# A change to a kernel

A Trainium2 kernel in Tile for eight cores. Each change is traced through the code before it is run; then its result is given, and at the end why.

## The inputs

From the reference program:

~~~python
D_MODEL = 1024
BATCH = 1
SEQ = 1024
DEPTH = 1
GRID_W = 64
CTX_LEN = 256
D_A = D_MODEL
SGU_GROUPS = 8
SGU_GROUP_DIM = D_A // SGU_GROUPS
SGU_CHUNK = 128
D_B = D_MODEL
HGRN_HEAD_DIM = 128
HGRN_HEADS = D_B // HGRN_HEAD_DIM
HGRN_CHUNK = 64
D_FF = 2816
CONV_W = 3
N_MOD = 6
RMS_EPS = 1e-6
LN_EPS = 1e-5
IN_SPLITS = (D_B, 2 * D_B, 3 * D_B, 4 * D_B, 4 * D_B + D_A, 4 * D_B + 2 * D_A, 5 * D_B + 2 * D_A, 5 * D_B + 2 * D_A + D_MODEL)
D_IN = 5 * D_B + 2 * D_A + 2 * D_MODEL
kernel_name = 'hybrid_sgu_hgrn2_convffn_prefix_dit'
_first_inputs = setup_float32
_narrow_inputs = setup_float32
~~~

The reference program's inputs, by name, type and shape, before any split over the cores:

~~~text
x: bfloat16 [1, 1024, 1024]
c: bfloat16 [1, 1024]
ctx: bfloat16 [1, 256, 1024]
c_ctx: bfloat16 [1024]
ada_w: bfloat16 [1, 1024, 6144]
ada_b: bfloat16 [1, 6144]
norm1_w: bfloat16 [1, 1024]
w_in: bfloat16 [1, 1024, 9216]
sgu_ln_w: bfloat16 [1, 1024]
sgu_ln_b: bfloat16 [1, 1024]
sgu_w: bfloat16 [1, 8, 128, 128]
sgu_b: bfloat16 [1, 8, 128]
hgrn_lower_bounds: bfloat16 [1, 2048]
hgrn_norm_w: bfloat16 [1, 128]
w_branch_a: bfloat16 [1, 1024, 1024]
w_branch_b: bfloat16 [1, 1024, 1024]
w_out: bfloat16 [1, 1024, 1024]
norm2_w: bfloat16 [1, 1024]
ffn_w_up: bfloat16 [1, 1024, 5632]
ffn_conv_w: bfloat16 [1, 3, 3, 2816]
ffn_conv_b: bfloat16 [1, 2816]
ffn_w_down: bfloat16 [1, 2816, 1024]
final_norm_w: bfloat16 [1024]
~~~

## The kernel

This version passes the check below. Parts that the changes do not touch are left out, as marked.

~~~python
import concourse.bass as bass
import concourse.tile as tile
from concourse import mybir
BF = mybir.dt.bfloat16
F32 = mybir.dt.float32
U16 = mybir.dt.uint16
ALU = mybir.AluOpType
ACT = mybir.ActivationFunctionType
AX = mybir.AxisListType
ALL8 = ("core_a", "core_b", "hbm")
GROUPS = [list(range(8))]
D = 1024
# ... lines 13 to 33 left out
class Kern:
# ... lines 35 to 48 left out
    def rsqrt(self, out, in_, scale, eps, n, tag):
        nc = self.nc
        nc.vector.tensor_scalar(out, in_, scale, eps, op0=ALU.mult, op1=ALU.add)
        nc.gpsimd.tensor_tensor(out, out, self.mhalf[:, 0:n], op=ALU.pow)
    def run(self):
# ... lines 54 to 61 left out
        ident = p0.tile([128, 128], BF, name="ident")
        pair = p0.tile([128, 128], F32, name="pair")
        self.mhalf = p0.tile([128, 16], F32, name="mhalf")
        s_g = p0.tile([128, 8, 2, 128], BF, name="s_g")
# ... lines 66 to 71 left out
        vT = p0.tile([128, 66], F32, name="vT")
# ... lines 73 to 89 left out
        x1 = p0.tile([128, D], BF, name="x1")
        sw = p0.tile([128, 128], BF, name="sw")
        lnb = p0.tile([128, 128], BF, name="lnb")
        bsb = p0.tile([128, 128], BF, name="bsb")
# ... lines 94 to 96 left out
        g.memset(ident[:], 1.0)
        g.affine_select(out=ident[:], in_=ident[:], compare_op=ALU.is_equal, fill=0.0, base=0, pattern=[[-1, 128]], channel_multiplier=1)
        with tc.sbuf_pool(name="p1", bufs=1) as p1:
            self.p1 = p1
            self.hT = p1.tile([128, 8, 1280], BF, name="hT", tag="hT")
            self.win = p1.tile([128, 9, 8, 128], BF, name="win", tag="win")
# ... lines 103 to 106 left out
            for d in "fb":
                self.X[d] = (p1.tile([128, 1024], F32, name="sg" + d, tag="sg" + d), p1.tile([128, 1024], BF, name="k" + d, tag="k" + d))
            with tc.psum_pool(name="ps1", bufs=1) as ps:
                self.ps = ps
                self.prologue()
                with tc.sbuf_pool(name="p1b", bufs=1, reuse_waits="tile") as pb:
                    self.pb = pb
                    self.mixer()
            with tc.sbuf_pool(name="p3", bufs=1, reuse_waits="tile") as p3:
                self.p3 = p3
# ... lines 117 to 120 left out
    def prologue(self):
        tc, nc, ins, ps = self.tc, self.nc, self.ins, self.ps
        sp, ac = nc.sync, nc.scalar
        V, S, G, T = nc.vector, nc.scalar, nc.gpsimd, nc.tensor
        with tc.sbuf_pool(name="p1a", bufs=1) as pa:
# ... lines 126 to 133 left out
            def ldw(part):
                sp.dma_start(out=self.win[:, part, :, :], in_=wv[:, :, bass.ds(pid * 128 + part * 1024, 128)])
# ... lines 136 to 152 left out
            wm = ps.tile([128, 128], F32, name="wm", tag="tp", bufs=2)
            for _ in range(6):
                T.matmul(wm[:], self.ident[:], self.ident[:], start=True, stop=True)
            mp = ps.tile([128, 16, 2], F32, name="mp", tag="mm", bufs=4)
            for j in range(16):
                T.matmul(mp[:, j, :], ada[:, j * 128 : j * 128 + 128], sc[:], start=True, stop=True)
            for _ in range(30):
                T.matmul(wm[:], self.ident[:], self.ident[:], start=True, stop=True)
            V.tensor_copy(self.modp1[:], mp[:])
            self.allgather(self.modr1[:], self.modp1[:].rearrange("p a b -> p (a b)"), "R p f -> S p R f", "mod1")
# ... lines 163 to 170 left out
            for part in (3, 5, 4, 8, 6, 7):
                ldw(part)
# ... lines 173 to 189 left out
            def trans(o, grp, k):
                for i, t in enumerate(grp):
                    T.transpose(o[:, i * 128 : i * 128 + 128], xt[:, t, k * 128 : k * 128 + 128], self.ident[:])
                return o
            def evac(tp, grp, k, vec, act):
                n = len(grp) * 128
                o = self.hT[:, k, grp[0] * 128 : grp[0] * 128 + n]
                if not act:
                    V.tensor_scalar(o, tp, self.a1[:, k, vec : vec + 1], sh1[:, k, vec : vec + 1], op0=ALU.mult, op1=ALU.add)
                else:
                    S.activation(o, tp, ACT.Identity, bias=sh1[:, k, vec : vec + 1], scale=self.a1[:, k, vec : vec + 1])
# ... lines 201 to 204 left out
            h0, h1, hc = [0, 1, 2, 3], [4, 5, 6, 7], [8, 9]
# ... lines 206 to 208 left out
            sq(2, "a")
            sq(3, "v")
            rs(2)
            norm(0)
            norm(1)
            norm(2)
            norm(3)
            for a in range(4):
                for b in range(4):
                    G.tensor_copy(self.pair[a * 32 : a * 32 + 32, b * 32 : b * 32 + 32], self.ident[a * 32 : a * 32 + 32, a * 32 : a * 32 + 32])
            vp = ps.tile([128, 66], BF, name="vp", tag="tp", bufs=2)
            T.transpose(vp[:], vr[:], self.ident[0:66, 0:66])
            V.tensor_copy(self.vT[:], vp[:])
            o0 = sum([bank("mm", 4) for _ in range(4)], [])
            t0 = [trans(o0[k], h0, k) for k in range(8)]
            V.tensor_reduce(self.mod1[:].rearrange("p a b -> p (a b)"), self.modr1[:].rearrange("p r f -> p f r"), axis=AX.X, op=ALU.add)
            bia = self.vT[:, 16:32].unsqueeze(2).to_broadcast([128, 16, 2])
# ... lines 226 to 233 stand in the diff
            rs(4)
            sq(6, "a")
            sq(7, "v")
# ... lines 237 to 243 stand in the diff
            self.q0 = self.projT(0, 0)
            sq(8, "a")
            sq(9, "v")
            rs(8)
# ... lines 248 to 274 stand in the diff
        sp, V, T = nc.sync, nc.vector, nc.tensor
        mq = ps.tile([128, 32, 2], F32, name="mq", tag="tp", bufs=2)
        for j in range(32):
            T.matmul(mq[:, j, :], self.ada1[:, j * 128 : j * 128 + 128], self.sc[:], start=True, stop=True)
        V.tensor_copy(self.modp2[:], mq[:])
        self.allgather(self.modr2[:], self.modp2[:].rearrange("p a b -> p (a b)"), "R p f -> S p R f", "mod2")
        sp.dma_start(out=self.scr2[:], in_=self.modp2[0:1, 0, :])
        pid = self.pid
        sp.dma_start(out=self.sw[:], in_=ins["sgu_w"][0, 0])
        sp.dma_start(out=self.lnb[:], in_=ins["sgu_ln_b"][0].partition_broadcast(128))
        sp.dma_start(out=self.bsb[:], in_=ins["sgu_b"][0, 0].partition_broadcast(128))
        for h in range(2):
            sp.dma_start(out=self.xown[h * 64 : h * 64 + 64, :], in_=ins["x"][0, bass.ds(pid * 64 + h * 512, 64), :])
        for c in range(4):
            sp.dma_start(out=self.fw[c * 32 : c * 32 + 32, :], in_=ins["final_norm_w"][c * 256 : c * 256 + 256].partition_broadcast(32))
        for w, name in ((self.wa, "w_branch_a"), (self.wb, "w_branch_b")):
            wvv = ins[name][0].rearrange("(k p) c -> p k c", p=128)
            for q in range(4):
                sp.dma_start(out=w[:, 2 * q : 2 * q + 2, :], in_=wvv[:, 2 * q : 2 * q + 2, :])
    def early(self, d, h):
        S = self.nc.scalar
        p = getattr(self, d + str(h))
# ... lines 297 to 307 stand in the diff
        hT, win = self.hT, self.win
        V, S, G, T = nc.vector, nc.scalar, nc.gpsimd, nc.tensor
        mrst = pb.tile([128, 8, 128], BF, name="mrst")
        G.memset(mrst[:], 1.0)
        G.memset(mrst[:, :, 0:1], 0.0)
        XG, CG = {}, {}
        for d in "fb":
            XG[d] = pb.tile([128, 1025], F32, name="g" + d, tag="g" + d)
            G.memset(XG[d][:, 0:1], 0.0)
            CG[d] = pb.tile([128, 257], F32, name="cg" + d)
            G.memset(CG[d][:, (256 if d == "f" else 0) :][:, 0:1], 1.0)
        o128 = pb.tile([128, 128], BF, name="o128")
        G.memset(o128[:], 1.0 / 128.0)
        QA = {}
        for d in "fb":
            QA[d] = pb.tile([128, 8, 4, 128], BF, name="Q" + d)
            for j in range(4):
# ... lines 325 to 327 left out
        mf = pb.tile([128, 128], BF, name="mf")
        mb = pb.tile([128, 128], BF, name="mb")
        for name, m, sgn in (("f", mf, 1), ("b", mb, -1)):
# ... lines 331 to 333 left out
        for d in "fb":
            A[d] = pb.tile([128, 8, 128], BF, name="A" + d)
            G.memset(A[d][:], 0.0)
        zer = pb.tile([128, 512], BF, name="zer")
        G.memset(zer[:], 0.0)
        X, CK = self.X, {}
        for d in "fb":
            CK[d] = pb.tile([128, 256], BF, name="ck" + d)
        for d in "fb":
            S.activation(XG[d][:, 1:], X[d][0][:], ACT.Ln)
        sq1 = pb.tile([128, 512], BF, name="sq1", tag="sq", bufs=2)
        S.activation(sq1[:], self.q1[:], ACT.Sigmoid)
        for d, part in (("f", 1), ("b", 2)):
            p = ps.tile([128, 256], F32, name="pc", tag="mm", bufs=4)
            for k in range(8):
                T.matmul(p[:], win[:, part, k, :], hT[:, k, 1024:1280], start=(k == 0), stop=(k == 7))
# ... lines 350 to 356 stand in the diff
        def scan(d):
            b = p1.tile([128, 8, 4, 32], F32, name="b" + d, tag="b" + d)
            bf_ = b[:].rearrange("p n j t -> p (n j t)")
            if d == "f":
                V.tensor_tensor_scan(bf_, mr, XG[d][:, 1:1025], 0.0, op0=ALU.mult, op1=ALU.add)
            else:
                V.tensor_tensor_scan(bf_, XG[d][:, 0:1024], mr, 0.0, op0=ALU.add, op1=ALU.mult)
            Bx[d] = b
        def refs(d):
            g, b = XG[d], Bx[d]
            fwd = d == "f"
            rc = 15 if fwd else 16
            ref = pb.tile([128, 8, 4], F32, name="ref" + d)
            tmp = pb.tile([128, 8, 18], F32, name="tmp" + d)
            exs = pb.tile([128, 8, 18], F32, name="exs" + d)
            exb = pb.tile([128, 8, 16], BF, name="exb" + d)
# ... lines 373 to 378 left out
            else:
                gl = g[:, 1:1025].rearrange("p (n t) -> p n t", n=8)[:, :, 127:128]
                V.tensor_copy(tmp[:, :, 0:4], ref[:])
                V.tensor_tensor(tmp[:, :, 4:5], b[:, :, 3, 31:32], gl, op=ALU.add)
                V.tensor_tensor(tmp[:, :, 5:6], tmp[:, :, 4:5], ref[:, :, 3:4], op=ALU.subtract)
            vers = []
            off = 6
            for j in ((0, 1, 2) if fwd else (1, 2, 3)):
                blk = (j + 1, 4) if fwd else (0, j)
                n_ = blk[1] - blk[0]
                rj = ref[:, :, j : j + 1].to_broadcast([128, 8, n_])
                ri = ref[:, :, blk[0] : blk[1]]
                if fwd:
                    V.tensor_tensor(tmp[:, :, off : off + n_], ri, rj, op=ALU.subtract)
                else:
                    V.tensor_tensor(tmp[:, :, off : off + n_], rj, ri, op=ALU.subtract)
                vers.append((j, blk, off))
                off += n_
            (V if fwd else G).tensor_tensor(b[:], b[:], ref[:].unsqueeze(3).to_broadcast([128, 8, 4, 32]), op=ALU.subtract)
# ... lines 398 to 417 stand in the diff
            for k in range(8):
                T.matmul(p[:], hT[:, k, t * 128 : t * 128 + 128], win[:, 3, k, :], start=(k == 0), stop=(k == 7))
            S.copy(ivt[:, t, 0, :], p[:])
        def pvi(t):
            p = ps.tile([128, 2, 128], F32, name="pvi", tag="mm", bufs=4)
            for k in range(8):
                T.matmul(p[:], hT[:, k, t * 128 : t * 128 + 128], win[:, 3:6:2, k, :], start=(k == 0), stop=(k == 7))
            return p
        def exps(d):
            b, r = Bx[d], R[d]
            bf_ = b[:].rearrange("p n j t -> p (n j t)")
            sgn = 1.0 if d == "f" else -1.0
            S.activation(r["exs"][:, :, 0:12], r["tmp"][:, :, 0:12], ACT.Exp)
            r["eQ"] = p1.tile([128, 1024], BF, name="eQ" + d, tag="sg" + d)
            r["K1"] = pb.tile([128, 1024], BF, name="K1" + d)
            r["K2"] = pb.tile([128, 2, 1024], BF, name="K2" + d, tag="g" + d)
            S.activation(r["K1"][:], bf_, ACT.Exp, scale=-sgn)
            S.activation(r["eQ"][:], bf_, ACT.Exp, scale=sgn)
        def keys(d):
            r = R[d]
# ... lines 438 to 441 left out
        def queries(d):
            r = R[d]
            Q = QA[d]
            dg = Q[:].rearrange("p n j (i t) -> p n (j i) t", i=4)[:, :, 0:16:5, :]
            V.tensor_tensor(dg, r["eQ"][:].rearrange("p (n j t) -> p n j t", n=8, j=4), q[:].rearrange("p (n j t) -> p n j t", n=8, j=4), op=ALU.mult)
            for j, blk, off in r["vers"]:
                n_ = blk[1] - blk[0]
                V.tensor_tensor(
                    Q[:, :, j, blk[0] * 32 : blk[1] * 32].rearrange("p n (i t) -> p n i t", t=32),
                    Q[:].rearrange("p n j (i t) -> p n (j i) t", i=4)[:, :, blk[0] * 5 : (blk[1] - 1) * 5 + 1 : 5, :],
                    r["exb"][:, :, off : off + n_].unsqueeze(3).to_broadcast([128, 8, n_, 32]),
                    op=ALU.mult,
                )
            r["Q"] = Q
        exps("f")
        pv = [pvi(t) for t in range(4)]
        keys("f")
# ... lines 459 to 469 stand in the diff
        def pog2(h, p, sq):
            V.scalar_tensor_tensor(sog[:, h * 512 : h * 512 + 512], sq[:], 1.0, p[:], op0=ALU.add, op1=ALU.mult)
        def pgate(gi, h):
            p = self.projT(7 + gi, h)
            S.activation(self.s_g[:, :, gi, h * 64 : h * 64 + 64], p[:].rearrange("p (j t) -> p j t", j=8), ACT.Tanh, scale=0.5)
        def k2t(d):
            tp = ps.tile([128, 1024], BF, name="k2tp", tag="tp", bufs=2)
            for n in range(8):
                T.transpose(tp[:, n * 128 : n * 128 + 128], R[d]["K2"][:, 0, n * 128 : n * 128 + 128], self.ident[:])
            S.copy(R[d]["K2"][:, 1, :], tp[:])
# ... lines 480 to 492 stand in the diff
        sog = pb.tile([128, 1024], BF, name="sog")
        KT, S0 = {}, {}
        def cstate(d):
            tp = ps.tile([128, 256], BF, name="ctp", tag="tp", bufs=2)
            for j in range(2):
                T.transpose(tp[:, j * 128 : j * 128 + 128], CE[d][:, j * 128 : j * 128 + 128], self.ident[:])
            KT[d] = pb.tile([128, 256], BF, name="ckt" + d)
            S.copy(KT[d][:], tp[:])
        def cstate2(d):
# ... lines 502 to 508 stand in the diff
            for t in rng:
                for k in range(8):
# ... lines 511 to 550 stand in the diff
            wu = p1.tile([128, 8, FS], BF, name="wup%d" % w, tag="b" + "fb"[w])
            nc.sync.dma_start(out=wu[:], in_=wuv[:, :, bass.ds(self.pid * FS + w * DFF, FS)])
            self.wup.append(wu)
        ORD = {"f": list(range(8)), "b": list(range(7, -1, -1))}
        Sst = dict(S0)
        KV = {}
        def kv(d, j, tag, bufs):
            KV[d, j] = ps.tile([128, 4, 128], F32, name="kvp", tag=tag, bufs=bufs)
            for jj in range(j, min(j + 4, 7)):
                m_ = ORD[d][jj]
                T.matmul(KV[d, j][:, jj % 4, :], R[d]["kt"][:, m_ * 128 : m_ * 128 + 128], ivt[:, m_, 0, :], start=True, stop=True)
        op = ps.tile([128, 8, 128], F32, name="op", tag="oo", bufs=1)
        def step(d, j):
            r, n = R[d], ORD[d][j]
            sbf = pb.tile([128, 128], BF, name="sbf" + d, tag="sbf" + d, bufs=8)
            if d == "f":
                G.tensor_scalar(sbf[:], Sst[d][:], r["exs"][:, n, 5:6], None, op0=ALU.mult)
            else:
# ... lines 569 to 575 stand in the diff
        orr = pb.tile([128, 8], F32, name="orr")
        on = p1.tile([128, 8, 128], BF, name="on", tag="sgb")
        mu = pb.tile([128, 8], F32, name="mu")
        var = pb.tile([128, 8], F32, name="var")
        rs = pb.tile([128, 8], F32, name="rs")
        vn = p1.tile([128, 8, 128], BF, name="vn", tag="kf")
        osq = p1.tile([128, 8, 128], BF, name="osq", tag="sgf")
        def hsl(a, h):
            if h == 0:
                return a[:, 2:6].unsqueeze(1)
            return a[:].rearrange("p (x y) t -> p x y t", y=2)[:, 0:4:3]
        def hsm(a, h):
            return a[:, 2:6].unsqueeze(1) if h == 0 else a[:].rearrange("p (x y) -> p x y", y=2)[:, 0:4:3]
        def osquare(h):
            S.activation(hsl(osq, h), hsl(op, h), ACT.Square)
        def osum(h):
            V.tensor_reduce(hsm(os_, h), hsl(osq, h), axis=AX.X, op=ALU.add)
            V.tensor_scalar(hsm(orr, h), hsm(os_, h), 1.0 / 128.0, 1e-6, op0=ALU.mult, op1=ALU.add)
            G.tensor_tensor(hsm(orr, h), hsm(orr, h), hsm(self.mhalf[:, 0:8], h), op=ALU.pow)
        def onorm(h):
            sc_ = hsm(orr, h).unsqueeze(3)
            V.tensor_tensor(hsl(on, h), hsl(op, h), sc_.to_broadcast(list(hsl(on, h).shape)), op=ALU.mult)
        def vnorm(rng):
            for t in rng:
                V.tensor_scalar(vn[:, t, :], gv[:, t, :], mu[:, t : t + 1], rs[:, t : t + 1], op0=ALU.subtract, op1=ALU.mult)
        NS = ((2, 3, 4, 5), (0, 1, 6, 7))
        def oT(h):
            tp = ps.tile([128, 512], BF, name="otp", tag="tp", bufs=2)
            for i, n in enumerate(NS[h]):
                T.transpose(tp[:, i * 128 : i * 128 + 128], on[:, n, :], self.ident[:])
            return tp
        def yb(h, tp):
            for i in range(2):
                n = NS[h][2 * i]
                hh, j0 = n // 4, n % 4 * 2
                V.scalar_tensor_tensor(
                    self.s_b[:, j0 : j0 + 4, hh * 64 : hh * 64 + 64],
                    tp[:, i * 256 : i * 256 + 256].rearrange("p (j t) -> p j t", j=4),
                    self.vT[:, 65:66],
                    sog[:, n * 128 : n * 128 + 256].rearrange("p (j t) -> p j t", j=4),
                    op0=ALU.mult,
                    op1=ALU.mult,
                )
        def mix(gq):
            mx = ps.tile([128, 4, 128], F32, name="mx", tag="mm", bufs=4)
            for i in range(4):
                T.matmul(mx[:, i, :], vn[:, gq * 4 + i, :], swT[:], start=True, stop=True)
            return mx
        def yaf(gq, mx):
            ya = pb.tile([128, 4, 128], BF, name="ya", tag="sq", bufs=2)
            V.scalar_tensor_tensor(ya[:], mx[:], self.vT[:, 64:65], addT[:].unsqueeze(1).to_broadcast([128, 4, 128]), op0=ALU.mult, op1=ALU.add)
            V.tensor_tensor(self.s_a[:, :, gq * 64 : gq * 64 + 64], ya[:].rearrange("p n t -> p (n t)").rearrange("p (j t) -> p j t", j=8), gu[:, gq * 512 : gq * 512 + 512].rearrange("p (j t) -> p j t", j=8), op=ALU.mult)
        for hh in range(2):
            T.matmul(op[:, hh * 4 : hh * 4 + 4, :].rearrange("p n t -> p (n t)"), self.ident[:], zer[:], start=True, stop=False, skip_group_check=True)
        def local(d):
            for n in range(8):
# ... lines 632 to 676 stand in the diff
        V.scalar_tensor_tensor(self.a2[:], self.mod2[:, 16:24, 0], 1.0, self.vT[:, 8:16], op0=ALU.add, op1=ALU.mult)
# ... lines 678 to 688 stand in the diff
        V.scalar_tensor_tensor(var[:], sts[:, :, 1], 1.0 / D, var[:], op0=ALU.mult, op1=ALU.subtract)
# ... lines 690 to 696 stand in the diff
        mx1 = mix(1)
        yaf(0, mx0)
        yaf(1, mx1)
        self.alltoall(self.r_a[:], self.s_a[:], "R p S f -> S p R f", "a2a_a")
        gp2 = ps.tile([128, 2, 128], F32, name="gp2", tag="mm", bufs=4)
        for i in range(2):
            for c in range(4):
                T.matmul(gp2[c * 32 : c * 32 + 32, i, :], self.gbf[:, 1, c * 2 + i : c * 2 + i + 1].to_broadcast([128, 32]), self.ident[:], start=True, stop=True, tile_position=(0, c * 32))
        S.copy(self.g2r[:], gp2[:].rearrange("p a b -> p (a b)"))
    def merge(self):
        tc, nc, ins, ps, p3, p1 = self.tc, self.nc, self.ins, self.ps, self.p3, self.p1
        V, S, G, T = nc.vector, nc.scalar, nc.gpsimd, nc.tensor
        pid = self.pid
        wup = self.wup
        wdA = p1.tile([128, 5, 2, D], BF, name="wdA", tag="hT")
        wdW = p1.tile([128, 4, 2, D], BF, name="wdW", tag="win")
        wdC = self.wa[:].rearrange("p (i u) c -> p i u c", u=2)
        cw = p3.tile([10, FS], BF, name="cw")
# ... lines 715 to 728 left out
        self.apad = apad = p3.tile([128, 3, 18, 66], BF, name="apad")
# ... lines 730 to 732 left out
        for h in range(2):
            sg = p3.tile([128, 8, 3, 64], BF, name="sg%d" % h)
            G.memset(sg[96:128, :, 2, :], 0.0)
            self.sg.append(sg)
        cwT = p3.tile([128, 3, 10], F32, name="cwT")
        V.memset(cwT[:], 0.0)
        ubs = p3.tile([128, 6], F32, name="ubs")
        V.memset(ubs[:], 0.0)
        self.PT = (0, 1, 2, 3)
        diag = p3.tile([128, 3, len(self.PT), 128], BF, name="diag")
        self.diag, self.cwT, self.ubs = diag, cwT, ubs
        mT = p1.tile([128, 8, 128], BF, name="mT", tag="kb")
        ta = p3.tile([128, 8, 128], BF, name="ta")
        tb = p3.tile([128, 8, 128], BF, name="tb")
        def branch(gi, hh):
            w, r, dst = ((self.wa, self.r_a, ta), (self.wb, self.r_b, tb))[gi]
            zp = ps.tile([128, 4, 128], F32, name="zp", tag="mm", bufs=4)
            for i in range(4):
                m = hh * 4 + i
                for k in range(8):
                    mm = T.matmul(zp[:, i, :], w[:, k, m * 128 : m * 128 + 128], r[:, k, :], start=(k == 0), stop=(k == 7))
                    if gi == 1 and hh == 0 and i == 0 and k == 0:
                        load_down(range(9), mm)
            s = slice(hh * 4, hh * 4 + 4)
            V.scalar_tensor_tensor(dst[:, s, :], self.r_g[:, s, gi, :], 1.0, zp[:], op0=ALU.add, op1=ALU.mult)
        def msum(hh):
            s = slice(hh * 4, hh * 4 + 4)
            V.tensor_tensor(mT[:, s, :], ta[:, s, :], tb[:, s, :], op=ALU.add)
        xp = [ps.tile([128, 512], F32, name="xp%d" % c, tag="dp", bufs=2) for c in range(2)]
        for c in range(2):
            T.matmul(xp[c][:], self.ident[:], self.xown[:, c * 512 : c * 512 + 512], start=True, stop=False)
# ... lines 764 to 770 left out
        cp = ps.tile([128, 3, 10], BF, name="cp", tag="tp", bufs=1)
        for t, (o, n) in enumerate(FT):
            T.transpose(cp[0:n, t, :], cw[:, o : o + n], self.ident[0:10, 0:10])
# ... lines 774 to 776 left out
        for w in range(2):
            for t, (o, n) in enumerate(FT):
# ... lines 779 to 793 left out
        for t in range(3):
            for i, j in enumerate(self.PT):
                G.tensor_scalar(diag[:, t, i, :], self.ident[:], cwT[:, t, j : j + 1], None, op0=ALU.mult)
# ... lines 797 to 800 left out
        ss = p3.tile([128, 2], F32, name="ss2")
        jk = p3.tile([128, 512], BF, name="jk2")
        for c in range(2):
            S.activation(jk[:], xp[c][:], ACT.Square, accum_out=ss[:, c : c + 1])
        r2 = p3.tile([128, 1], F32, name="r2")
        V.tensor_tensor(r2[:], ss[:, 0:1], ss[:, 1:2], op=ALU.add)
# ... lines 807 to 809 left out
        S.activation(h2[:, 512:1024], xp[1][:], ACT.Copy, scale=r2[:])
        tps = []
        for kh in range(2):
            tp = ps.tile([128, 4, 128], BF, name="h2tp", tag=("tp", "cv")[kh], bufs=1)
            for k in range(4):
                T.transpose(tp[:, k, :], h2[:, (kh * 4 + k) * 128 : (kh * 4 + k) * 128 + 128], self.ident[:])
            tps.append(tp)
        self.hr = []
        for h in range(2):
            rh = p3.tile([128, 2, 8, 256], BF, name="rh%d" % h, tag="rh%d" % h)
            for kh in range(2):
                sh = p3.tile([128, 4, 64], BF, name="sh%d%d" % (h, kh))
                (V.tensor_copy if h == 0 else S.copy)(sh[:], tps[kh][:, :, h * 64 : h * 64 + 64])
                self.allgather(rh[:, kh], sh[:].rearrange("p k t -> p (k t)"), "R p f -> S p R f", "ag_h%d%d" % (h, kh))
            self.hr.append(rh)
        for k in range(4, 8):
            for w in range(2):
                V.tensor_scalar(wup[w][:, k, :], wup[w][:, k, :], self.a2[:, k : k + 1], None, op0=ALU.mult)
# ... lines 828 to 833 stand in the diff
        apad = self.apad
        def up(w, t, h):
            o, n = FT[t]
            p = ps.tile([128, 512], F32, name="up", tag="mm", bufs=4)
            rh = self.hr[h][:].rearrange("p a r (k t) -> p a k r t", k=4)
            for k in range(8):
                mm = T.matmul(p[0:n, :], self.wup[w][:, k, o : o + n], rh[:, k // 4, k % 4, :, :], start=(k == 0), stop=(k == 7))
                if k == 7 and w == 0 and t == 0 and h == 1:
                    self.load_rest(mm)
            return p
        def fa(t, h):
            o, n = FT[t]
            p = up(0, t, h)
            S.activation(apad[0:n, t, 1 + h * 8 : 9 + h * 8, 1:65], p[0:n, :].rearrange("p (r c) -> p r c", c=64), ACT.Identity, bias=self.ubs[0:n, t : t + 1])
        def tap(t, h, j):
            n = FT[t][1]
            dy, dx = j // 3, j % 3
            return apad[0:n, t, h * 8 + dy : h * 8 + dy + 8, dx : dx + 64]
        def fconv(t, h):
            n = FT[t][1]
            cp = ps.tile([128, 8, 64], F32, name="cvp", tag="cv", bufs=1)
            for i, j in enumerate(self.PT):
                T.matmul(cp[0:n], self.diag[0:n, t, i, 0:n], tap(t, h, j), start=(i == 0), stop=(i == len(self.PT) - 1))
            acc = p3.tile([128, 8, 64], F32, name="acc", tag="acc", bufs=2)
            src = cp
            for j in range(9):
                if j not in self.PT:
                    V.scalar_tensor_tensor(acc[0:n], tap(t, h, j), self.cwT[0:n, t, j : j + 1], src[0:n], op0=ALU.mult, op1=ALU.add)
                    src = acc
            return acc
        def fv(t, h, acc):
            n = FT[t][1]
            ge = p3.tile([128, 512], BF, name="ge", tag="ge", bufs=2)
            S.activation(ge[0:n, :], acc[0:n].rearrange("p r c -> p (r c)"), ACT.Gelu_apprx_tanh, bias=self.cwT[0:n, t, 9:10])
            vp = up(1, t, h)
            V.scalar_tensor_tensor(self.sg[h][0:n, :, t, :], vp[0:n, :].rearrange("p (j t) -> p j t", t=64), self.ubs[0:n, 3 + t : 4 + t], ge[0:n, :].rearrange("p (j t) -> p j t", t=64), op0=ALU.add, op1=ALU.mult)
# ... lines 870 to 882 stand in the diff
                for t, (o, n) in enumerate(FT):
                    for c in range(4):
                        T.matmul(dp[c * 32 : c * 32 + 32, :], rg[h][0:n, r, t * 64 + o32 : t * 64 + o32 + 32], self.wdn[r, t][:, c * 256 : c * 256 + 256], start=(r == 0 and t == 0), stop=(r == 7 and t == 2), tile_position=(0, c * 32))
        F = [dict() for _ in range(4)]
        def fin1(q, dp):
            y = p3.tile([128, 256], F32, name="y%d" % q)
# ... lines 889 to 895 stand in the diff
            pp = ps.tile([128, 1], F32, name="pp", tag="tp", bufs=1)
            T.matmul(pp[:], self.pair[:], F[q]["fs"][:], start=True, stop=True)
            fr = p3.tile([128, 1], F32, name="fr%d" % q)
            self.rsqrt(fr[:], pp[:], 1.0 / D, 1e-6, 1, "r4")
            so = p3.tile([128, 256], BF, name="so%d" % q)
            V.scalar_tensor_tensor(so[:], F[q]["y"][:], fr[:], self.fw[:], op0=ALU.mult, op1=ALU.mult)
            if q % 2 == 0:
                self.ro = p3.tile([128, 2, 8, 256], BF, name="ro%d" % (q // 2), tag="rh%d" % (q // 2))
            ro = self.ro[:, q % 2]
            self.allgather(ro, so[:], "R p f -> S p R f", "ag_o%d" % q)
            ov = self.outs[0][0, q // 2 * 512 : q // 2 * 512 + 512, :].rearrange("(j a t) (c f) -> a c t j f", j=8, a=2, c=4)[q % 2]
            for c in range(4):
                eng = nc.sync if c % 2 == 0 else nc.scalar
                eng.dma_start(out=ov[c], in_=ro[c * 32 : c * 32 + 32, :, :])
        fa(0, 0)
        fa(1, 0)
        fa(0, 1)
        a00 = fconv(0, 0)
        fa(1, 1)
        a10 = fconv(1, 0)
        fa(2, 0)
        fa(2, 1)
        a20 = fconv(2, 0)
        fv(0, 0, a00)
        a01 = fconv(0, 1)
        fv(1, 0, a10)
        fv(2, 0, a20)
        xchg(0)
        a11 = fconv(1, 1)
        fv(0, 1, a01)
        a21 = fconv(2, 1)
# ... lines 927 to 933 stand in the diff
            fin1(q - 1, dp[q - 1])
            down(q, range(6), dp[q])
            fin2(q - 1)
            down(q, range(6, 8), dp[q])
        fin1(3, dp[3])
        fin2(3)
~~~

## The check

Each version is built for the chip and then run in the instruction-level simulator with its race detector on. The run must end, and the outputs must be finite and agree with the reference within bounds. A version can fail by a data race, a semaphore race, a deadlock, NaN or inf, wrong values, a read of memory that it has not written, or a refusal by the build. The simulator fills memory that was never written with NaN and refuses most reads of bytes that still belong to an earlier tile. Tile gives a tile its slot at its first write; tiles of one tag take their slots in the order in which the code first writes them, while other ready work may be reordered; a deadlock over slots is found when the kernel is built. The race detector takes semaphore waits and drains, with what follows from them, as order. Queue order serves between TensorE's matmuls and transposes, except in the row-tile case below; on another engine it does not order a compute instruction's write after an earlier compute instruction's read, whatever the distance. It also counts as data races, when nothing orders them, two engines on one PSUM bank and 32-partition quadrant, reads included; two matmuls from different row tiles of one tiling mode into one bank and quadrant; and two Pool instructions in which different Q7 cores both read or both write the same 16 partitions, the cores being counted from each operand's start partition. A wait on an engine's compute instruction covers its earlier compute instructions. Most reads of SBUF or PSUM bytes last written under another tensor's name are refused, padding included.

## Change 1, to the kernel above

~~~diff
--- before.py
+++ after.py
@@ -226,8 +226,8 @@
             V.tensor_tensor(self.mod1[:], self.mod1[:], bia, op=ALU.add)
             nw = self.vT[:, 0:8].unsqueeze(2).to_broadcast([128, 8, 2])
             V.scalar_tensor_tensor(self.a1[:], self.mod1[:, 8:16, :], 1.0, nw, op0=ALU.add, op1=ALU.mult)
-            AK = (1, 4, 6)
-            for k in range(8):
+            AK = (2, 3, 6)
+            for k in (0, 2, 1, 3, 4, 6, 5, 7):
                 evac(t0[k], h0, k, 0, k in AK)
             sq(4, "a")
             sq(5, "v")
@@ -237,7 +237,7 @@
             rs(6)
             for t in range(4, 8):
                 norm(t)
-            self.f0 = self.projT(1, 0)
+            self.f0 = self.projT(1, 0, order=(0, 2, 1, 4, 3, 5, 6, 7))
             self.early("f", 0)
             self.b0 = self.projT(2, 0)
             self.early("b", 0)
@@ -248,27 +248,25 @@
             ow = ps.tile([128, 4, 512], BF, name="tpw", tag="oo", bufs=1)
             o1 = bank("tp", 2) + bank("tp", 2) + [ow[:, k, :] for k in range(4)]
             t1 = [trans(o1[k], h1, k) for k in range(8)]
-            BK = (1, 3, 6)
-            for k in range(4):
+            BK = (2, 3, 6, 7)
+            for k in (0, 2, 1, 3, 4, 6, 5, 7):
                 evac(t1[k], h1, k, 0, k in BK)
             norm(8)
             norm(9)
-            for k in range(4, 8):
-                evac(t1[k], h1, k, 0, k in BK)
+            self.f1 = self.projT(1, 1, order=(0, 1, 2, 4, 5, 3, 6, 7))
             sq0 = pa.tile([128, 512], BF, name="sq0")
             S.activation(sq0[:], self.q0[:], ACT.Sigmoid)
+            V.tensor_tensor(self.q[:, 0:512], sq0[:], self.q0[:], op=ALU.mult)
+            self.early("f", 1)
+            V.tensor_scalar(self.vT[:, 65:66], self.vT[:, 65:66], 0.5, None, op0=ALU.mult)
+            self.b1 = self.projT(2, 1)
+            self.early("b", 1)
             o2 = bank("tp", 2) + bank("tp", 2)
             o2 = [o2[k // 2][:, k % 2 * 256 : k % 2 * 256 + 256] for k in range(8)]
             for k in range(8):
                 trans(o2[k], hc, k)
-            self.f1 = self.projT(1, 1)
             for k in range(8):
                 evac(o2[k], hc, k, 1, False)
-            self.early("f", 1)
-            V.tensor_tensor(self.q[:, 0:512], sq0[:], self.q0[:], op=ALU.mult)
-            V.tensor_scalar(self.vT[:, 65:66], self.vT[:, 65:66], 0.5, None, op0=ALU.mult)
-            self.b1 = self.projT(2, 1)
-            self.early("b", 1)
             self.q1 = self.projT(0, 1)
     def mods2(self):
         nc, ins, ps = self.nc, self.ins, self.ps
@@ -297,11 +295,11 @@
         sg, kk = self.X[d]
         S.activation(sg[:, h * 512 : h * 512 + 512], p[:], ACT.Sigmoid)
         S.activation(kk[:, h * 512 : h * 512 + 512], p[:], ACT.Sigmoid, scale=-1.0)
-    def projT(self, part, half, tag="mm"):
+    def projT(self, part, half, order=range(8)):
         nc, ps = self.nc, self.ps
         p = ps.tile([128, 512], F32, name="pj", tag="mm", bufs=4)
-        for k in range(8):
-            nc.tensor.matmul(p[:], self.win[:, part, k, :], self.hT[:, k, half * 512 : half * 512 + 512], start=(k == 0), stop=(k == 7))
+        for k in order:
+            nc.tensor.matmul(p[:], self.win[:, part, k, :], self.hT[:, k, half * 512 : half * 512 + 512], start=(k == order[0]), stop=(k == order[7]))
         return p
     def mixer(self):
         tc, nc, ins, ps, pb, p1 = self.tc, self.nc, self.ins, self.ps, self.pb, self.p1
@@ -350,7 +348,6 @@
             o = 0 if d == "f" else 1
             S.activation(CG[d][:, o : o + 256], p[:], ACT.Sigmoid)
             S.activation(CK[d][:], p[:], ACT.Sigmoid, scale=-1.0)
-        self.mods2()
         Bx = {}
         mr = mrst[:].rearrange("p n t -> p (n t)")
         R = {}
@@ -398,20 +395,19 @@
             R[d] = dict(tmp=tmp, exs=exs, exb=exb, vers=vers, jv=0 if fwd else 3)
         scan("f")
         refs("f")
+        self.mods2()
+        q = self.q
+        V.tensor_tensor(q[:, 512:1024], sq1[:], self.q1[:], op=ALU.mult)
         scan("b")
         refs("b")
         CE = {}
-        for d in "fb":
-            e = pb.tile([128, 256], BF, name="ce" + d)
+        def cdecay(d):
+            e = CE[d] = pb.tile([128, 256], BF, name="ce" + d)
             if d == "f":
                 V.tensor_tensor_scan(e[:, ::-1], CG[d][:, 256:0:-1], zer[:, 0:256], 1.0, op0=ALU.mult, op1=ALU.add)
             else:
                 V.tensor_tensor_scan(e[:], CG[d][:, 0:256], zer[:, 0:256], 1.0, op0=ALU.mult, op1=ALU.add)
-            CE[d] = e
-        q = self.q
-        V.tensor_tensor(q[:, 512:1024], sq1[:], self.q1[:], op=ALU.mult)
-        for d in "fb":
-            V.tensor_tensor(CE[d][:], CE[d][:], CK[d][:], op=ALU.mult)
+            V.tensor_tensor(e[:], e[:], CK[d][:], op=ALU.mult)
         ivt = p1.tile([128, 10, 2, 128], BF, name="ivt")
         for t in (8, 9):
             p = ps.tile([128, 128], F32, name="pci", tag="tp", bufs=2)
@@ -459,11 +455,12 @@
         for t in range(2):
             S.copy(ivt[:, t, :, :], pv[t][:])
         queries("f")
+        cdecay("f")
+        cdecay("b")
         exps("b")
         for t in range(2, 4):
             S.copy(ivt[:, t, :, :], pv[t][:])
-        def pog(h):
-            p = self.projT(6, h)
+        def pog(p):
             sq = pb.tile([128, 512], BF, name="sq", tag="sq", bufs=2)
             S.activation(sq[:], p[:], ACT.Tanh, scale=0.5)
             return p, sq
@@ -480,13 +477,17 @@
             R[d]["kt"] = R[d]["K2"][:, 1, :]
         def scores(d):
             r = R[d]
-            mu = (mf if d == "f" else mb)[:].bitcast(U16)
+            r["sa"] = []
             for gq in range(2):
                 sa = ps.tile([128, 4, 128], F32, name="sap", tag="mm", bufs=4)
                 for i in range(4):
                     n = gq * 4 + i
                     for j in range(4):
                         T.matmul(sa[j * 32 : j * 32 + 32, i, :], r["K1"][:, n * 128 + j * 32 : n * 128 + j * 32 + 32], r["Q"][:, n, j, :], start=True, stop=True, tile_position=(0, j * 32))
+                r["sa"].append(sa)
+        def masked(d):
+            mu = (mf if d == "f" else mb)[:].bitcast(U16)
+            for gq, sa in enumerate(R[d]["sa"]):
                 V.copy_predicated(A[d][:, gq * 4 : gq * 4 + 4, :], mu.unsqueeze(1).to_broadcast([128, 4, 128]), sa[:])
         gv = p1.tile([128, 8, 128], BF, name="gv")
         gu = pb.tile([128, 1024], BF, name="gu")
@@ -502,7 +503,7 @@
             sp0 = ps.tile([128, 128], F32, name="sp0", tag="tp", bufs=2)
             for j in range(2):
                 T.matmul(sp0[:], KT[d][:, j * 128 : j * 128 + 128], ivt[:, 8 + j, 0, :], start=(j == 0), stop=(j == 1))
-            S0[d] = pb.tile([128, 128], F32, name="S" + d, tag="S" + d, bufs=3)
+            S0[d] = pb.tile([128, 128], F32, name="S" + d, tag="S" + d, bufs=4)
             S.copy(S0[d][:], sp0[:])
         pv4 = ps.tile([128, 4, 2, 128], F32, name="pv4", tag="oo", bufs=1)
         def pvb(rng):
@@ -511,40 +512,33 @@
                     T.matmul(pv4[:, t - 4, :, :], hT[:, k, t * 128 : t * 128 + 128], win[:, 3:6:2, k, :], start=(k == 0), stop=(k == 7), skip_group_check=True)
         pvb((4,))
         scores("f")
-        pvb((5, 6))
         keys("b")
+        masked("f")
+        pvb((5, 6, 7))
         queries("b")
         cstate("f")
         cstate("b")
-        pvb((7,))
-        cstate2("f")
-        cstate2("b")
-        for i in range(2):
-            S.copy(ivt[:, 4 + 2 * i : 6 + 2 * i, :, :], pv4[:, 2 * i : 2 * i + 2, :, :])
-        scores("b")
-        u0 = self.projT(4, 0)
-        S.activation(gu[:, 0:512], u0[:], ACT.Gelu_apprx_tanh)
-        k2t("f")
-        k2t("b")
-        u1 = self.projT(4, 1)
         sw, lnb, bsb = self.sw, self.lnb, self.bsb
         tp = ps.tile([128, 128], BF, name="swp", tag="tp", bufs=2)
         T.transpose(tp[:], sw[:], self.ident[:])
         swT = pb.tile([128, 128], BF, name="swT")
         S.copy(swT[:], tp[:])
-        S.activation(gu[:, 512:1024], u1[:], ACT.Gelu_apprx_tanh)
+        for i in range(2):
+            S.copy(ivt[:, 4 + 2 * i : 6 + 2 * i, :, :], pv4[:, 2 * i : 2 * i + 2, :, :])
+        k2t("f")
+        scores("b")
+        masked("b")
+        cstate2("f")
+        cstate2("b")
+        u0 = self.projT(4, 0)
+        k2t("b")
+        S.activation(gu[:, 0:512], u0[:], ACT.Gelu_apprx_tanh)
         def vstat(t):
             S.activation(gv[:, t, :], ivt[:, t, 1, :], ACT.Gelu_apprx_tanh, accum_out=self.st[:, t, 0:1])
             junk = pb.tile([128, 128], BF, name="vjunk", tag="vjunk", bufs=1)
             S.activation(junk[:], gv[:, t, :], ACT.Square, accum_out=self.st[:, t, 1:2])
         def vgather():
             self.allgather(self.strv[:], self.st[:].rearrange("p a b -> p (a b)"), "R p f -> S p R f", "stats")
-        adp = ps.tile([128, 128], F32, name="adp", tag="mm", bufs=4)
-        T.matmul(adp[:], lnb[:], swT[:], start=True, stop=False)
-        T.matmul(adp[:], o128[:], bsb[:], start=False, stop=True)
-        addT = pb.tile([128, 128], F32, name="addT")
-        S.copy(addT[:], adp[:])
-        gates = [(1, 1), (0, 0), (0, 1)]
         self.wup = []
         wuv = ins["ffn_w_up"][0].rearrange("(k p) c -> p k c", p=128)
         for w in range(2):
@@ -569,7 +563,7 @@
                 S.activation(sbf[:], Sst[d][:], ACT.Copy, scale=r["exs"][:, n, 5:6])
             T.matmul(op[:, n, :], r["Q"][:, n, r["jv"], :], sbf[:], start=False, stop=False, skip_group_check=True)
             if j < 7:
-                Sn = pb.tile([128, 128], F32, name="S" + d, tag="S" + d, bufs=3)
+                Sn = pb.tile([128, 128], F32, name="S" + d, tag="S" + d, bufs=4)
                 V.scalar_tensor_tensor(Sn[:], Sst[d][:], r["exs"][:, n, 4:5], KV[d, j // 4 * 4][:, j % 4, :], op0=ALU.mult, op1=ALU.add)
                 Sst[d] = Sn
         os_ = pb.tile([128, 8], F32, name="os_")
@@ -632,45 +626,19 @@
                 T.matmul(op[:, n, :], A[d][:, n, :], ivt[:, n, 0, :], start=False, stop=False, skip_group_check=True)
         local("f")
         kv("f", 0, "mm", 4)
+        kv("f", 4, "tp", 2)
         kv("b", 0, "mm", 4)
-        kv("f", 4, "tp", 2)
         kv("b", 4, "tp", 2)
         local("b")
         def steps(*js):
             for j in js:
                 for d in "fb":
                     step(d, j)
-        steps(0, 1)
-        og0 = pog(0)
-        vstat(0)
-        vstat(1)
-        steps(2, 3)
-        og1 = pog(1)
-        vstat(2)
-        vstat(3)
-        steps(4, 5)
-        sts = pb.tile([128, 8, 2], F32, name="sts")
-        steps(6)
-        osquare(0)
-        osum(0)
-        steps(7)
-        osquare(1)
-        for t in range(4, 8):
-            vstat(t)
-        vgather()
-        g00 = self.projT(8, 0)
-        S.activation(self.s_g[:, :, 1, 0:64], g00[:].rearrange("p (j t) -> p j t", j=8), ACT.Tanh, scale=0.5)
-        pgate(*gates[0])
-        osum(1)
-        onorm(0)
-        tp0 = oT(0)
-        pog2(0, *og0)
-        pog2(1, *og1)
-        onorm(1)
-        tp1 = oT(1)
-        pgate(*gates[1])
-        yb(0, tp0)
-        yb(1, tp1)
+        u1 = self.projT(4, 1)
+        steps(0, 1, 2, 3, 4)
+        S.activation(gu[:, 512:1024], u1[:], ACT.Gelu_apprx_tanh)
+        p_og0 = self.projT(6, 0)
+        steps(5, 6)
         V.tensor_reduce(self.mod2[:].rearrange("p a b -> p (a b)"), self.modr2[:].rearrange("p r f -> p f r"), axis=AX.X, op=ALU.add)
         m2 = self.mod2[:, :, 0]
         V.tensor_tensor(m2, m2, self.vT[:, 32:64], op=ALU.add)
@@ -678,11 +646,39 @@
         V.tensor_copy(self.sh2b[:], self.mod2[:, 8:16, 0])
         V.tensor_scalar(self.gbf[:, 0, :], self.mod2[:, 0:8, 0], 0.5, None, op0=ALU.mult)
         V.tensor_copy(self.gbf[:, 1, :], self.mod2[:, 24:32, 0])
+        osquare(0)
+        osum(0)
+        steps(7)
+        osquare(1)
+        p_og1 = self.projT(6, 1)
+        for t in range(8):
+            vstat(t)
+        vgather()
+        og0 = pog(p_og0)
+        og1 = pog(p_og1)
+        osum(1)
+        onorm(0)
+        pog2(0, *og0)
+        tp0 = oT(0)
+        pgate(1, 0)
+        onorm(1)
+        yb(0, tp0)
+        pog2(1, *og1)
+        tp1 = oT(1)
+        pgate(1, 1)
+        yb(1, tp1)
         for hh in range(2):
             gp = ps.tile([128, 4, 128], F32, name="gp", tag="tp", bufs=2)
             for i in range(4):
                 T.matmul(gp[:, i, :], self.gbf[:, 0, hh * 4 + i : hh * 4 + i + 1].to_broadcast([128, 128]), self.ident[:], start=True, stop=True)
             S.copy(self.grow[:, hh * 512 : hh * 512 + 512], gp[:].rearrange("p a b -> p (a b)"))
+        adp = ps.tile([128, 128], F32, name="adp", tag="mm", bufs=4)
+        T.matmul(adp[:], lnb[:], swT[:], start=True, stop=False)
+        T.matmul(adp[:], o128[:], bsb[:], start=False, stop=True)
+        addT = pb.tile([128, 128], F32, name="addT")
+        S.copy(addT[:], adp[:])
+        pgate(0, 0)
+        sts = pb.tile([128, 8, 2], F32, name="sts")
         V.tensor_reduce(sts[:].rearrange("p a b -> p (a b)"), self.strv[:].rearrange("p r f -> p f r"), axis=AX.X, op=ALU.add)
         V.tensor_scalar(mu[:], sts[:, :, 0], 1.0 / D, None, op0=ALU.mult)
         V.tensor_tensor(var[:], mu[:], mu[:], op=ALU.mult)
@@ -690,7 +686,7 @@
         V.tensor_scalar(var[:], var[:], 0.0, 1e-5, op0=ALU.max, op1=ALU.add)
         G.tensor_tensor(rs[:], var[:], self.mhalf[:, 0:8], op=ALU.pow)
         self.alltoall(self.r_b[:], self.s_b[:], "R p S f -> S p R f", "a2a_b")
-        pgate(*gates[2])
+        pgate(0, 1)
         self.alltoall(self.r_g[:].rearrange("p r g t -> p r (g t)"), self.s_g[:].rearrange("p r g t -> p r (g t)"), "R p S f -> S p R f", "a2a_g")
         vnorm(range(8))
         mx0 = mix(0)
@@ -828,6 +824,10 @@
         x1 = self.x1
         for c in range(2):
             S.copy(x1[:, c * 512 : c * 512 + 512], xp[c][:])
+        self.x1c = p3.tile([128, 4, 256], BF, name="x1c")
+        for q in range(4):
+            for c in range(4):
+                nc.sync.dma_start(out=self.x1c[c * 32 : c * 32 + 32, q, :], in_=x1[q * 32 : q * 32 + 32, c * 256 : c * 256 + 256])
     def ffn(self):
         tc, nc, ins, ps, p3 = self.tc, self.nc, self.ins, self.ps, self.p3
         V, S, G, T = nc.vector, nc.scalar, nc.gpsimd, nc.tensor
@@ -870,13 +870,6 @@
         rg = [self.p1.tile([128, 8, 192], BF, name="rg%d" % h, tag="sg" + "fb"[h]) for h in range(2)]
         def xchg(h):
             self.alltoall(rg[h][:], self.sg[h][:].rearrange("p s a t -> p s (a t)"), "R p S f -> S p R f", "a2a_d%d" % h)
-        def resid(q):
-            fp = ps.tile([128, 256], F32, name="fp", tag="mm", bufs=4)
-            for c in range(4):
-                T.matmul(fp[c * 32 : c * 32 + 32, :], self.ident[:, q * 32 : q * 32 + 32], self.x1[:, c * 256 : c * 256 + 256], start=True, stop=True, tile_position=(0, c * 32))
-            xc = p3.tile([128, 256], F32, name="x1c%d" % q)
-            S.copy(xc[:], fp[:])
-            return xc
         def down(q, rs, dp):
             h, o32 = q // 2, q % 2 * 32
             for r in rs:
@@ -889,7 +882,7 @@
             jk = p3.tile([128, 256], BF, name="jky")
             fs = p3.tile([128, 1], F32, name="fs%d" % q)
             V.tensor_tensor(y[:], dp[:], self.g2r[:], op=ALU.mult)
-            V.tensor_tensor(y[:], y[:], x1c[q][:], op=ALU.add)
+            V.tensor_tensor(y[:], y[:], self.x1c[:, q, :], op=ALU.add)
             V.scalar_tensor_tensor(jk[:], y[:], 1.0, y[:], op0=ALU.mult, op1=ALU.mult, accum_out=fs[:])
             F[q].update(y=y, fs=fs)
         def fin2(q):
@@ -927,7 +920,6 @@
         fv(1, 1, a11)
         fv(2, 1, a21)
         xchg(1)
-        x1c = [resid(q) for q in range(4)]
         dp = [ps.tile([128, 256], F32, name="dp", tag="dp", bufs=2) for _ in range(4)]
         down(0, range(8), dp[0])
         for q in range(1, 4):
~~~

### Trace

1. Hunks in order.
- Prologue 226: AK and the order of `evac` over t0 change; hT columns 0 to 511, the "mm" banks of o0.
- 237: f0 gets a k order.
- 248: BK and the evac order of t1 change; f1, the q product, early f1, b1 and early b1 move ahead of the o2 transposes. Tags "mm", "tp", "oo".
- `projT`: loses `tag`, gains `order`; start and stop follow `order[0]` and `order[7]`.
- `mods2` moves after `refs("f")`; the second q product moves up; CE is built by `cdecay`.
- `pog` takes a tile; `scores` splits into `scores` and `masked`; S0 and Sn go from 3 to 4 bufs.
- pvb, cstate, k2t, swT, u0 and u1 are reordered.
- adp, steps, mod2, vstat, og, pgate, oT and yb are reordered.
- merge: x1c by DMA instead of matmul; `resid` goes; fin1 reads `self.x1c[:, q, :]`.

2. projT order. Does each order cover 0..7 once? (0,2,1,4,3,5,6,7) and (0,1,2,4,5,3,6,7) do. The first trip has k = 0 with start, the last k = 7 with stop, and the middle trips accumulate on the one engine. The default `range(8)` has [0] = 0 and [7] = 7. No printed caller passes `tag`.

3. Evacs. (0,2,1,3,4,6,5,7) is a permutation; all eight slices of hT are written for both halves. ScalarE or VectorE only changes who writes; `evac` has both arms with the same a1 and sh1.

4. Prologue slots. "mm" has 4 bufs: o0's four banks are all read by evac before f0, b0, q0 and f1 take slots. b1 is the fifth tile after them and needs f0's slot; `self.early("f", 0)` is emitted before. q1 needs a second free slot; early b0 is before it, and q0's readers are too. "tp": o1 takes two tiles, read by the t1 evacs, then o2 takes two, read by evac. norm(8) and norm(9) still stand before `trans(o2[k], hc, k)`. f1 reads hT 512 to 1023, all written by the t1 evacs just above. Each slot wait points backwards in the code, so no cycle.

5. mods2 after refs f. Are modp2, sw, lnb or bsb read earlier now? The first read of sw is `T.transpose(tp[:], sw[:], ...)`, well after; modr2 is read after `steps(5, 6)`. mq takes a "tp" slot before pci, and its copy is in mods2. Where ada1 lives is in left-out lines; nothing printed points against it.

6. cdecay. Its reads CG, CK and zer are written before; `cstate` reads CE after `cdecay("f")` and `cdecay("b")`. The multiplication by CK stays inside. Closed.

7. scores and masked. `scores("f")` fills two "mm" tiles while pv's four have copies emitted. `masked("f")` follows keys b, which wait for exps b on ScalarE, and that does not depend on sap. scores b takes the other two; u0 then needs a sap f slot, read by `masked("f")` earlier. `r["Q"]` for b is set by `queries("b")` before `scores("b")`. `A[d]` is zeroed beforehand.

8. KV and steps. "mm" after u0: kv f0, kv b0, u1, and for u1 sap b's masks are already emitted. p_og0 takes u0's slot (its Gelu is emitted) or sap's. p_og1 comes after steps 0..6, so kv f0 and b0 (j = 0..3) are done. "tp": kv f4 and b4 follow the ctp, swp, sp0 and k2tp tiles, all copied. They are last read at j = 6; oT comes later. With 4 bufs, Sn at j = 3 is the fifth S tile and takes S0's slot, last read at j = 0. Two extra slots of 512 bytes add 1 KiB; the total cannot be formed from the printed lines.

9. osquare(0) reads op n = 2..5. After step 6, f has reached n = 6 and b n = 1, so those four are complete. Step 7 writes n = 7 and n = 0 in the same two banks; PSUM pairs of two engines within a tensor are serialized by Tile, so no conflict on a bank arises.

10. sog. Who writes it? `sog[:, h * 512 : h * 512 + 512]` in pog2: h = 0 gives columns 0..511, h = 1 gives 512..1023. Who reads it? `yb(h, tp)` takes `sog[:, n * 128 : n * 128 + 256]` with `n = NS[h][2 * i]`, and `NS = ((2, 3, 4, 5), (0, 1, 6, 7))`.
- yb(0), i = 0: n = 2, columns 256..511, inside half 0.
- yb(0), i = 1: n = 4, columns 512..767, inside half 1.
- yb(1), i = 0: n = 0, columns 0..255; i = 1: n = 6, columns 768..1023.
So yb(0) needs both pog2 calls.

11. Is pog2(1) ahead of yb(0)? New order: `pog2(0, *og0)`, `tp0 = oT(0)`, `pgate(1, 0)`, `onorm(1)`, `yb(0, tp0)`, `pog2(1, *og1)`. Before the change both pog2 calls preceded both yb calls. Now the second instruction of yb(0) reads columns 512..767 while only 0..511 have been written.

12. Could the tracking swap them? Dependencies follow the written order: the read comes first, so pog2(1) becomes a write after that read and is held behind it. `sog = pb.tile([128, 1024], BF, name="sog")` has no other printed writer: no memset and no other tile on its own tag. Bytes 1024..1535 of the row therefore hold either nothing ever written or what a tile of the closed p1a pool, whose space pb may reuse, left there. The first gives the NaN fill; the second is a read of bytes last written under another name. Either is a read of memory not written under this tile. It is no race: both instructions are on VectorE, and Tile orders the later write.

13. The gates. pgate (1,0), (1,1), (0,0), (0,1) cover s_g's four quarters; the last is before the a2a_g exchange. Each projT tile takes one of four "mm" slots; p_og0 and p_og1 are held till pog2, leaving two for pgate(1,0) and pgate(1,1). adp follows with readers emitted. Of the "tp" tiles, the two gp, which follow otp 0 and 1, wait on yb calls earlier in the code. Closed. The "sq" tag: sq1, two Tanh tiles, two ya; the second Tanh tile needs sq1's slot, read by the early q product.

14. vstat: eight calls write st for t = 0..7 before vgather; ivt 4..7 are copied from pv4 earlier. sts is allocated before its reduction. addT and swT are written before `mix` and `yaf`.

15. x1c. Each DMA moves x1 rows q*32.. and columns c*256.. to partitions c*32.. of x1c; for q = 3, c = 3 that is rows 96..127, columns 768..1023. That is the block the removed identity matmul picked. SBUF to SBUF, bf16 both sides with no cast, so legal on the sync queue. All 16 blocks are filled before fin1.

16. Weighing. Slots, accumulations and the x1c copy hold. The finding of steps 10 to 12 occurs on every schedule: yb(0) reads 256 columns of sog before their only write. The forecast is a refused read of unwritten or foreign bytes; NaN spreading from the fill through s_b is the second way it could show, and a build refusal is less likely.

Verdict before the run: it reads memory that it has not written, or goes out of bounds (chance of passing: 3 in 100).

### Result

The version read memory that it had not written, or went out of bounds.

~~~text
concourse.bass_interp.WorkerFailure: Worker process crashed during simulation: 2 (exit code 1)
Worker 2 raised RuntimeError: Attempt to read data for sbuf tensor sog_736 (id: 104) accessed memory that's uninitialized
~~~

## Trying a fix

Steps 10 to 12 found this: the refused tensor sog_736 is `sog`, of which `yb(0, tp0)` reads columns 512 to 767 before `pog2(1, *og1)` writes them. The repair has to put that call first.

~~~diff
--- before.py
+++ after.py
@@ -663,6 +663,6 @@
         pgate(1, 0)
         onorm(1)
+        pog2(1, *og1)
         yb(0, tp0)
-        pog2(1, *og1)
         tp1 = oT(1)
         pgate(1, 1)
~~~

Both halves of `sog` are now written before either `yb` call reads them. `pog2(1, *og1)` needs only p_og1 and its Tanh tile, both produced earlier, so no slot wait turns forward and no byte is added. The remaining risk is a fault that the refused read hid, such as the space for `x1c` or the fourth S slots, but the build completed, which makes that unlikely. Chance of passing: 90 in 100.

The patched version passed the check.

The pass confirms that with `pog2(1, *og1)` ahead of `yb(0, tp0)` the read is served and no further fault shows in the check; the patched version was not run on a chip. It is a cure. It gives up the change's placing of `yb(0, tp0)` before the second `pog2` call, and the rest of the change stays. Directly after `pog2(0, *og0)` would be another place to mend.

## Why change 1 failed

Tile takes dependencies from the written order: a write that stands after a read in the code waits behind it and cannot feed it. The rule is Tile's, and the columns come from the code's index arithmetic. Before the change both `pog2` calls stood ahead of both `yb` calls, which protected these reads. A chip would be harmed too: stale bytes would be multiplied into `self.s_b`, which `a2a_b` sends on (not run).

The trace in hindsight. The forecast was right. Steps 10 and 11 decided it: the columns read at n = 4, set against the new call order. The read was refused, and no NaN had to spread. Step 5 left where ada1 lives open because the lines are left out. The patched version differs from the failing one only in the place of `pog2(1, *og1)`, so the slot, gate and x1c orders of the other steps stood the check.

To carry over. When calls on halves of a buffer are interleaved, compute the columns each call reads and writes; the same argument `h` in writer and reader need not mean the same half.
